# A change to a kernel

A Trainium2 kernel in raw Bass. Each change is traced through the code before it is run; then its result is given, and at the end why.

## The inputs

From the reference program:

~~~python
D_MODEL = 1024
BATCH = 1
SEQ = 512
DEPTH = 1
DEC_BATCH = 8
DEC_SEQ = 1
PAST_LEN = 2048
PAGE_SIZE = 128
H_A = 4
DK_A = 128
DV_A = 128
W_QK_A = H_A * DK_A
W_V_A = H_A * DV_A
C_CONV = 2 * W_QK_A + W_V_A
CONV_W = 4
CHUNK = 64
H_B = 8
HD_B = 64
W_B = H_B * HD_B
MOBA_BLOCK = 256
MOBA_TOPK = 3
Q_BLOCK = 64
ROPE_THETA = 500000.0
ROT_DIM = HD_B // 4
D_FF = 4 * D_MODEL
EPS = 1e-6
SPLIT_SIZES = (C_CONV, W_V_A, H_A, H_A, W_B, W_B, W_B, D_MODEL, D_MODEL)
N_IN = C_CONV + W_V_A + 2 * H_A + 3 * W_B + 2 * D_MODEL
F32 = jnp.float32
kernel_name = 'hybrid_gated_delta_moba_step'
_drawn_inputs = setup_inputs
def setup_inputs(seed: int = 0) -> dict:
    key = jax.random.key(seed)
    keys = jax.random.split(key, 20)
    n_pages = PAST_LEN // PAGE_SIZE
    n_pool = (DEC_BATCH * n_pages * 5) // 4
    def normal(k, shape, scale):
        return jax.random.normal(k, shape, F32) * scale
    def gain(k, shape):
        return 1.0 + normal(k, shape, 0.02)
    perm = jax.random.permutation(keys[4], n_pool)
    page_table = perm[:DEC_BATCH * n_pages].reshape(DEC_BATCH, n_pages).astype(jnp.int32)
    dt = jnp.exp(jax.random.uniform(keys[9], (DEPTH, H_A), F32, math.log(1e-3), math.log(1e-1)))
    return {
        'x_prompt': normal(keys[0], (BATCH, SEQ, D_MODEL), 1.0),
        'x_sample': normal(keys[1], (DEC_BATCH, DEC_SEQ, D_MODEL), 1.0),
        'cache_k': normal(keys[2], (DEPTH, n_pool, PAGE_SIZE, H_B, HD_B), 1.0),
        'cache_v': normal(keys[3], (DEPTH, n_pool, PAGE_SIZE, H_B, HD_B), 1.0),
        'page_table': page_table,
        'state_delta': normal(keys[5], (DEPTH, DEC_BATCH, H_A, DK_A, DV_A), 0.05),
        'state_conv': normal(keys[6], (DEPTH, DEC_BATCH, CONV_W - 1, C_CONV), 1.0),
        'norm1_w': gain(keys[7], (DEPTH, D_MODEL)),
        'w_in': normal(keys[8], (DEPTH, D_MODEL, N_IN), D_MODEL ** -0.5),
        'conv_w': normal(keys[10], (DEPTH, CONV_W, C_CONV), CONV_W ** -0.5),
        'a_log': jnp.log(jax.random.uniform(keys[11], (DEPTH, H_A), F32, 1.0, 16.0)),
        'dt_bias': dt + jnp.log(-jnp.expm1(-dt)),
        'delta_norm_w': gain(keys[12], (DEPTH, DV_A)),
        'w_proj_a': normal(keys[13], (DEPTH, W_V_A, D_MODEL), W_V_A ** -0.5),
        'w_proj_b': normal(keys[14], (DEPTH, W_B, D_MODEL), W_B ** -0.5),
        'w_out': normal(keys[15], (DEPTH, D_MODEL, D_MODEL), D_MODEL ** -0.5),
        'norm2_w': gain(keys[16], (DEPTH, D_MODEL)),
        'w_up': normal(keys[17], (DEPTH, D_MODEL, D_FF), D_MODEL ** -0.5),
        'w_down': normal(keys[18], (DEPTH, D_FF, D_MODEL), D_FF ** -0.5),
        'norm_f_w': gain(keys[19], (D_MODEL,)),
    }
def setup_inputs(seed=0):
    import zlib
    import numpy as np
    out = dict(_drawn_inputs(seed))
    spreads = {}
    factors = {'delta_norm_w': 65.478,
     'norm2_w': 9.353,
     'norm_f_w': 23.397,
     'cache_k': 4.447,
     'cache_v': 4.073}
    for name, (base, spread) in spreads.items():
        noise = np.random.default_rng([zlib.crc32(name.encode()), seed]).standard_normal(out[name].shape)
        drawn = base * np.exp(spread * noise) if base else spread * noise
        out[name] = jnp.asarray(drawn.astype(out[name].dtype))
    for name, factor in factors.items():
        out[name] = (out[name] * factor).astype(out[name].dtype)
    return out
~~~

## The kernel

This version passes the check below. Parts that the changes do not touch are left out, as marked.

~~~python
from contextlib import ExitStack
import numpy as np
import concourse.bass as bass
from concourse import mybir
ALU = mybir.AluOpType
ACT = mybir.ActivationFunctionType
AX = mybir.AxisListType
F32 = mybir.dt.float32
F32R = mybir.dt.float32r
I32 = mybir.dt.int32
U8 = mybir.dt.uint8
P = 128
# ... lines 13 to 20 left out
HA, DA = 4, 128
CC = 3 * HA * DA
# ... lines 23 to 33 left out
NCH = SEQ // CHUNK
NORM_AT, TURN_AT = 0, 2
NA = HB * SEQ // P
# ... lines 37 to 48 left out
K_ID, K_ONE, K_TRI, K_CAUS, K_STRICT, K_INCT, K_LT8, K_ROPE = 0, 128, 256, 384, 512, 640, 768, 832
K_PAGE = K_ROPE + 5 * ROT
K_N = K_PAGE + HB
# ... lines 52 to 70 left out
U_C, U_Z, U_TURN = 13, 25, 7
# ... lines 72 to 76 left out
KEYS_BEFORE = sum(keys_in_unit(u) for u in range(U_C)) + sum(keys_in_step(n) for n in range(NA))
# ... lines 78 to 135 left out
def hybrid_step(nc, const_f, const_m, x_prompt, x_sample, cache_k, cache_v, page_table, state_delta, state_conv,
# ... lines 137 to 144 left out
    with ExitStack() as ctx:
# ... lines 146 to 167 left out
        cf = at("cf", [P, K_N])
# ... lines 169 to 178 left out
        gg = at("gg", [P, 5, HA])
        gt = at("gt", [P, 5, HA])
        gc = at("gc", [P, NCH, HA])
        egc = at("egc", [P, NCH, HA])
        glx = at("glx", [P, NCH, 2 * HA])
        ckb = at("ckb", [P, NCH, HA])
        qks = at("qks", [P, NCH, 2 * HA])
# ... lines 186 to 236 left out
        sq_ = [at("sqb0", [P, HA, DA], F32, r1 + 20480), at("sqb1", [P, HA, DA], F32, r1 + 26624)]
        st = at("st", [P, 2, HA, DA], F32, r1 + 22528)
        tm = at("tm", [P, NCH, CC], F32, r1 + 28672)
# ... lines 240 to 255 left out
        An = at("An", [P, 2, HA, P], F32, d0 + 12288)
        qkt = at("qkt", [P, 2, HA, P], F32, d0 + 16384)
# ... lines 258 to 276 left out
        ps = ctx.enter_context(nc.psum_tensor("ps", [P, 8 * 512], F32))
        def bank(b, n=512, rows=P):
            return ps[0:rows, b * 512:b * 512 + n]
        def unit_ps(b):
            return ps[:, b * 1024 + 256:b * 1024 + 256 + NT]
        ident, ones = cf[:, K_ID:K_ID + P], cf[:, K_ONE:K_ONE + P]
        def sem(name):
            return ctx.enter_context(nc.semaphore(name))
        def bc(ap, shape):
            return ap.broadcast_to(shape)
# ... lines 287 to 289 left out
            "stored", "stored_kv", "stored_cs", "ht_kept", "ht_landed", "id_landed", "wr_landed", "qb_kept", "qb_landed", "qb_rest")]
        x_landed = [x_landed0, x_landed1, x_landed2, x_landed3, x_landed4]
        w_landed = [sem(f"w_landed{i}") for i in range(4)]
        kv_landed = [sem(f"kv_landed{i}") for i in range(4)]
        a_own, v_own, g_own = sem("a_own"), sem("v_own"), sem("g_own")
        w_split_hi, w_split_lo, unit_done = sem("w_split_hi"), sem("w_split_lo"), sem("unit_done")
# ... lines 296 to 302 stand in the diff
            on_ready on_turned on_gated ona_h_out ona_l_out sm_t1 sm_outer sm_outer_out gate_out mix_ready
            mh_out ml_out h_out sq2_out ssum_ready hx_h hx_l rel_out relsq_out uu_ready uh_out ul_out yt_turned
            hw_out yf_sums yf_root yf_inv ys_out ys_done y_act y_dve v_scaled vb_masked vb_turned att_norm att_turned""".split()
        S = {n: sem(n) for n in names}
        once = {
            "vector": """fw_out scr_out masks_out rope_q ba_out sp_in gate_ready gc_out own_out sm_conv z_out0 sm_silu z_out1
                sm_bd z_out2 sm_ms z_out3 ssr_in sm_kq sm_bc sm_dlt sm_oms sel_red bias_ready lg_biased row_sums den_out
# ... lines 310 to 323 left out
        def done(name):
            engine, i = once_at[name]
            return once_sem[engine], i + 1
# ... lines 327 to 347 left out
        def split_high(act, u, base=0):
# ... lines 349 to 352 left out
            act.activation(w_high[:, u % 2], w_raw[:, s], ACT.Copy).then_inc(S_hi, 1)
        def split_low(dve, u, base=0):
            dve.wait_ge(S_hi, base + (u + 1))
            dve.tensor_tensor(w_low[:, u % 2], w_raw[:, u % 4], w_high[:, u % 2].bitcast(F32),
                              ALU.subtract).then_inc(S_lo, 1)
# ... lines 358 to 388 left out
        def _(sp):
            sp.dma_start(cf[:, 0:P], const_f[:, 0:P]).then_inc(id_landed, 16)
# ... lines 391 to 395 left out
            sp.dma_start(cf[:, P:], const_f[:, P:]).then_inc(c_landed, 16)
            sp.dma_start(cmf[:], const_m.rearrange("p (a l c) -> p a l c", a=2, l=LEVELS)).then_inc(c_landed, 16)
            sp.dma_start(alog[:], bc(a_log, [P, HA])).then_inc(c_landed, 16)
            sp.dma_start(dtb[:], bc(dt_bias, [P, HA])).then_inc(c_landed, 16)
# ... lines 400 to 441 left out
            def value_groups(b):
                for r in range(8):
                    sp.wait_ge(S["pv_done"], b * 8 + (r - 3))
# ... lines 445 to 449 left out
            for r in range(8):
                if r < 4:
                    sp.wait_ge(S["k_red"], GROUPS - 3 + r)
                else:
                    sp.wait_ge(S["pv_done"], r - 3)
# ... lines 455 to 489 left out
        def _(g):
            g.wait_ge(qb_landed, 16)
            link = Link(g, g_own)
            rope = cf[:, K_ROPE:K_PAGE].rearrange("p (t c) -> p t c", t=5)
            def rotate(x, cos, sin, tmp):
# ... lines 495 to 499 left out
                link(g.tensor_tensor(x1, tmp[0], tmp[1], ALU.subtract))
                return g.tensor_tensor(x2, tmp[2], tmp[3], ALU.add)
            def rotate_keys():
# ... lines 503 to 506 left out
                c4 = [bc(rope[:, 0:4, o:o + HALF].rearrange("p t (o d) -> p t o d", o=1), [P, 4, HB, HALF])
                      for o in (0, HALF)]
                rotate(x, c4[0], c4[1], [tmp[0][:, :, 0:8], tmp[0][:, :, 8:16], tmp[1][:, :, 0:8], tmp[1][:, :, 8:16]])\
                    .then_inc(S["rope_k"], 1)
            def rotate_new_key():
                g.wait_ge(S["mts_out"], 8)
                x = mts[:, WB:2 * WB].rearrange("b (h d) -> b h d", d=DB)
                cs = [bc(rope[0:NS, 4:5, o:o + HALF], [NS, HB, HALF]) for o in (0, HALF)]
                rotate(x, cs[0], cs[1], [t[0:NS, :].rearrange("b (h d) -> b h d", d=HALF) for t in (s1, s2, s3, s4)])\
# ... lines 516 to 521 stand in the diff
                behind[taken + 1] = u + 3
                taken += keys_in_unit(u)
            for n in range(NA):
                if n and n % 2 == 0:
                    behind[taken + keys_in_step(n)] = U_C + 2 + n // 2
                taken += keys_in_step(n)
            for b in range(NS):
                for r in range(8):
                    if b * 8 + r == 8:
                        g.wait_ge(qb_rest, 16)
# ... lines 532 to 537 stand in the diff
                    g.tensor_tensor(ring[:, r % 4], ring[:, r % 4], bc(qb[:, b:b + 1, :], [P, 2, WB]), ALU.mult)\
                        .then_inc(S["k_prod"], 1)
            def by_head(ap):
                return ap.rearrange("p (h d) -> p h d", h=HA)
# ... lines 542 to 547 stand in the diff
                        g.wait_ge(*done("gate_ready"))
                        g.wait_ge(S["tm_out"], 12)
                    g.tensor_tensor(vv, vv, wide(beta[:, c]), ALU.mult).then_inc(S["v_scaled"], 1)
                    g.wait_ge(S["q_turned"], c + 1)
                    g.wait_ge(S["qg_scaled"], c + 1)
                    g.wait_ge(S["k_scaled"], c + 1)
                    g.wait_ge(S["gl_out"], c + 1)
# ... lines 555 to 560 stand in the diff
        @block.scalar
        def _(act):
            A = act.activation
            link = Link(act, a_own)
            act.dma_start(wr[R_N1:R_N1 + 8, :], norm1_w[0].rearrange("(t p) -> t p", p=P)).then_inc(wr_landed, 16)
            act.dma_start(wr[R_N2:R_N2 + 8, :], norm2_w[0].rearrange("(t p) -> t p", p=P)).then_inc(wr_landed, 16)
# ... lines 567 to 571 left out
            for i, t in enumerate(TILES):
                n = P if t < 4 else NS
                act.wait_ge(x_landed[t], 16)
                A(junk[0:n, :], xin[0:n, t, :], ACT.Square, scale=DM ** -0.5, accum_out=ss[0:n, t:t + 1])\
                    .then_inc(S["x_squares"], 1)
                act.wait_ge(S["x_squares"], i + 1)
                A(rstd[0:n, t:t + 1], ss[0:n, t:t + 1], ACT.Sqrt, bias=eps[0:n]).then_inc(S["x_roots"], 1)
            act.wait_ge(S["xn_ready"], 1)
            A(xh[:, :, SEQ:NT], xn[:, 0, 0:KT * NS].rearrange("p (k b) -> p k b", k=KT), ACT.Copy)\
                .then_inc(S["xh_out"], 1)
            split_high(act, 0)
            for half in range(2):
                act.wait_ge(S["y_turned"], 3 + 2 * half)
                for i, k in enumerate(SPLIT_ORDER):
                    act.wait_ge(S["xl_out"], KT * half + max(i, 1))
                    A(token_half(xh[:, k], half), turned_half(k, half), ACT.Copy,
                      scale=fw[:, R_N1 + k:R_N1 + k + 1]).then_inc(S["xh_out"], 1)
            split_high(act, 1)
            def kept_raw(i):
# ... lines 591 to 593 left out
                A(ht[:, 4 * part:4 * part + 4, t * P:t * P + n],
                  bank(7).rearrange("p (k c) -> p k c", k=4)[:, :, 0:n], ACT.Copy).then_inc(S["ht_out"], 1)
            def turned_out(m):
# ... lines 597 to 601 left out
                A(dst, src, ACT.Copy).then_inc(S["mt_out"], 1)
            def conv_turned_out(j):
                act.wait_ge(S["tm_turned"], j + 1)
                A(tm[:, :, j * P:(j + 1) * P], turn_bank.rearrange("p (t c) -> p t c", t=4), ACT.Copy)\
# ... lines 606 to 608 left out
            def head_out(n):
                act.wait_ge(S["qk_turned"], n + 1)
                A((qt if n < 4 else kt)[:, n % 4], bank(7), ACT.Copy, scale=ATT_SCALE if n < 4 else 1.0)\
                    .then_inc(S["qk_out"], 1)
            for u, (kind, j, _) in enumerate(UNITS1[:U_C]):
                split_high(act, u + 2)
                act.wait_ge(unit_done, u + 1)
                if kind in "qkv":
# ... lines 617 to 619 left out
                    A(mq[:, m % 2], mix_ps(u), ACT.Copy).then_inc(unit_out, 1)
                    if kind == "v":
                        act.wait_ge(unit_out, u + 1)
                        A(vnew_s[:, j], mq[:, m % 2, SEQ:NT], ACT.Copy).then_inc(S["vn_out"], 1)
                        act.wait_ge(S["vn_out"], j + 1)
                else:
                    A(baf[:], unit_ps(u % 2)[0:8, :], ACT.Copy).then_inc(unit_out, 1)
# ... lines 627 to 636 left out
                if u == 7:
                    act.wait_ge(*done("ba_out"))
                    A(beta[:], ba[:, :, 0:HA], ACT.Tanh, scale=0.5).then_inc(*did("sig_out"))
# ... lines 640 to 642 left out
                    A(gt[:], gt[:], ACT.Ln, bias=1.0).then_inc(*did("sp_out"))
                if U_TURN <= u:
                    head_out(u - U_TURN + u // 12)
                if u == 12:
                    act.wait_ge(*done("gc_out"))
                    A(egc[:], gc[:], ACT.Exp).then_inc(*did("egc_out"))
            def conv_taps(m):
# ... lines 650 to 654 left out
                A(tail[:, m], woven_ps(m)[:, SEQ - 3:NT], ACT.Copy).then_inc(unit_out, 1)
# ... lines 656 to 659 left out
            def z_tanh(m):
                act.wait_ge(unit_done, U_C + m + 1)
                A(zs[:, m - NC12], woven_ps(m), ACT.Tanh, scale=0.5).then_inc(unit_out, 1)
            def turned_probs(n):
                act.wait_ge(S["pt_turned"], n + 1)
                if n >= 2:
                    act.wait_ge(S["att_pv"], n - 1)
                M = (n // HB + 1) * P
                A(probt[:, n % 2, 0:M], bank(6, M), ACT.Copy).then_inc(S["pt_out"], 1)
# ... lines 669 to 675 left out
            def attention_high(c):
# ... lines 677 to 679 left out
                A(onb_h[:, :, c * P:(c + 1) * P], turn_bank.rearrange("p (t c) -> p t c", t=4),
                  ACT.Copy).then_inc(S["onb_h_out"], 1)
# ... lines 682 to 690 left out
            for n in range(NA):
# ... lines 692 to 706 left out
                if n == 24:
                    A(eg8[:], gg[0:NS, 4, :], ACT.Exp).then_inc(*did("sm_eg"))
# ... lines 709 to 714 left out
                if n >= 24 and n % 2 == 0:
                    c = (n - 24) // 2
                    if c:
                        act.wait_ge(S["sq_red"], c)
                    else:
                        act.wait_ge(S["tm_out"], 8)
                    A(sqc[:].rearrange("p a d -> p (a d)"), tm[:, c, 0:2 * HA * DA], ACT.Square).then_inc(S["sq_out"], 1)
# ... lines 722 to 730 left out
            act.wait_ge(*done("ssr_in"))
            A(qks[:], qks[:], ACT.Sqrt)
# ... lines 733 to 735 left out
            act.wait_ge(S["att_pv"], NA)
# ... lines 737 to 741 left out
            def gate(n):
# ... lines 743 to 748 left out
                A((gate_a if n < 8 else gate_b)[:, n % 8], gate_ps(n), ACT.Tanh, scale=0.5).then_inc(S["gate_out"], 1)
                split_high(act, u + 2)
            gate(0)
            def by_head(ap):
                return ap.rearrange("p (h c) -> p h c", h=HA)
            filled = delta_fill()
            for i, (stage, c) in enumerate(delta_order()):
                p, rep = c % 2, c // 2
                lv = int(stage[-1]) if stage[-1].isdigit() else 0
# ... lines 758 to 769 stand in the diff
                    act.wait_ge(S["ktr_turned"], c + 1)
                    A(Em[:, p], Y, ACT.Copy).then_inc(S["kt_out"], 1)
                elif stage == "start":
                    act.wait_ge(S["e_turned"], c + 1)
                    A(Em[:, p], Y, ACT.Copy).then_inc(S["e_out"], 1)
                    act.wait_ge(S["qg_turned"], c + 1)
                    A(qgt[:, p], X, ACT.Copy).then_inc(S["qgt_out"], 1)
                elif stage.startswith("left"):
                    act.wait_ge(S[f"lv_q{p}"], n_lv)
                    A(sq_[p][:], X, ACT.Copy).then_inc(S[f"lv_q_out{p}"], 1)
                elif stage == "inverse_k":
                    act.wait_ge(S["wt_sums"], c + 1)
                    A(Dm[:, p], X, ACT.Copy).then_inc(S["wt_out"], 1)
                elif stage == "new_v":
                    act.wait_ge(S["vn_sums"], c + 1)
                    A(An[:, p], Y, ACT.Copy).then_inc(S["vn_new"], 1)
                elif stage == "new_state":
                    act.wait_ge(S["o_sums"], c + 1)
                    A(sq_[p][:], Y, ACT.Square).then_inc(S["osq_out"], 1)
                elif stage == "normalise":
                    act.wait_ge(S["on_ms"], c + 1)
                    A(on_st[:, p], on_st[:, p], ACT.Sqrt).then_inc(S["on_root"], 1)
                elif stage == "keep_out":
# ... lines 793 to 795 left out
                    A(ona_h[:, :, c * P:(c + 1) * P], An[:, p], ACT.Copy).then_inc(S["ona_h_out"], 1)
                for what, k in filled[i]:
# ... lines 798 to 805 left out
                    elif what == "sm_oh":
                        act.wait_ge(*done("sm_on"))
                        A(ona_h[:, :, SEQ:NT], sn[:].rearrange("p (h b) -> p h b", h=HA), ACT.Copy).then_inc(*did("sm_oh"))
                    elif what == "lg_exp":
                        act.wait_ge(*done("lg_biased"))
                        A(lg[:], lg[:], ACT.Exp, scale=ATT_SCALE).then_inc(*did("lg_exp"))
                        A(own[:], own[:], ACT.Exp, scale=ATT_SCALE).then_inc(*did("own_exp"))
                    elif what == "tail_out":
                        act.wait_ge(*done(f"tail_turned{k}"))
                        act.wait_ge(S["k_prod"], GROUPS)
                        A(cst[:, 512 * k:512 * k + 512], bank(7, 512, 3 + NS), ACT.Copy).then_inc(*did(f"tail_out{k}"))
# ... lines 817 to 822 left out
            act.wait_ge(S["ona_l_out"], NCH)
            act.dma_start(state[:], state_delta[0].rearrange("b h d e -> d (b h) e")).then_inc(st_landed, 16)
            act.wait_ge(S["sm_t1"], 2)
            link(A(dlt[:], bank(4, DA, 32), ACT.Copy))
            A(knt[:], bank(5, DA, 32), ACT.Copy).then_inc(*did("sm_t1o"))
# ... lines 828 to 830 left out
            A(onb_h[:, :, SEQ:NT], s4[:, 0:32].rearrange("p (c b) -> p c b", c=4), ACT.Copy).then_inc(*did("os_h"))
            gate(15)
            for j in range(8):
                split_high(act, U_MERGE + j + 2)
                act.wait_ge(S["mix_ready"], j + 1)
                A(mh[:, j], mx_[:], ACT.Copy, scale=0.5).then_inc(S["mh_out"], 1)
            for j in range(8):
# ... lines 838 to 842 left out
                A(xh[:, j], ht[:, j], ACT.Copy, scale=fw[:, R_N2 + j:R_N2 + j + 1]).then_inc(S["hx_h"], 1)
            def mlp(g, last=False):
                for i in range(16):
                    if 1 <= i <= 8:
                        act.wait_ge(S["uu_ready"], g * 8 + i)
                        A(mh[:, i - 1], uu[:, (i - 1) % 2], ACT.Copy).then_inc(S["uh_out"], 1)
# ... lines 849 to 855 left out
                    if last and i >= 8:
# ... lines 857 to 861 left out
                        A(hw[:, j], ht[:, j], ACT.Copy, scale=fw[:, R_NF + j:R_NF + j + 1]).then_inc(S["hw_out"], 1)
# ... lines 863 to 867 left out
            A(ys[:], ps[0:NS, 2048:2048 + DM], ACT.Copy).then_inc(S["ys_out"], 1)
            act.wait_ge(S["yf_sums"], 1)
            A(rstd[:, 0:4], ps[:, 0:4], ACT.Sqrt, bias=eps[:], scale=1.0 / DM).then_inc(S["yf_root"], 1)
            A(rstd[0:NS, 4:5], ps[0:NS, 4:5], ACT.Sqrt, bias=eps[0:NS], scale=1.0 / DM).then_inc(S["yf_root"], 1)
            act.wait_ge(S["yf_inv"], 2)
            for i, (t, turned, first) in enumerate(((0, 3, 1024), (2, 4, 2048))):
                act.wait_ge(S["yt_turned"], turned)
                A(yy[:, t], ps[:, first:first + DM], ACT.Copy, scale=rstd[:, t:t + 1]).then_inc(S["y_act"], 1)
# ... lines 876 to 878 left out
        def _(v):
# ... lines 880 to 900 left out
            TT(xl[:, :, SEQ:NT], xn[:, 0, 0:KT * NS].rearrange("p (k b) -> p k b", k=KT),
               xh[:, :, SEQ:NT].bitcast(F32), ALU.subtract).then_inc(S["xl_out"], 1)
            split_low(v, 0)
            for half in range(2):
                for i, k in enumerate(SPLIT_ORDER):
                    v.wait_ge(S["xh_out"], KT * half + i + 2)
                    STT(token_half(xl[:, k], half), turned_half(k, half), fw[:, R_N1 + k:R_N1 + k + 1],
                        token_half(xh[:, k], half).bitcast(F32), ALU.mult, ALU.subtract).then_inc(S["xl_out"], 1)
# ... lines 909 to 968 left out
            for u, (kind, j, _) in enumerate(UNITS1[:U_C]):
# ... lines 970 to 987 left out
                if u == 10:
                    v.wait_ge(*done("gc_sums"))
                    v.tensor_copy(gc[:].rearrange("p c h -> p (c h)"), bank(7, NCH * HA)).then_inc(*did("gc_out"))
                if u == 6:
                    link(TT(gg[:], ba[:, :, HA:], bc(dtb[:].rearrange("p (o h) -> p o h", o=1), [P, 5, HA]), ALU.add))
                    link(TS(gt[:], gg[:], -1.0, None, ALU.mult))
                    TT(gt[:], gg[:], gt[:], ALU.max).then_inc(*did("sp_in"))
# ... lines 995 to 1005 left out
            def attention_low(c):
                v.wait_ge(S["onb_h_out"], c + 1)
                TT(onb_l[:, :, c * P:(c + 1) * P], turn_bank.rearrange("p (t c) -> p t c", t=4),
                   onb_h[:, :, c * P:(c + 1) * P].bitcast(F32), ALU.subtract).then_inc(S["onb_l_out"], 1)
            def normalise_rows(q_t):
# ... lines 1011 to 1016 left out
                v.wait_ge(S["att_pv"], HB * (q_t + 1))
                TT(att_n[:].rearrange("p (h d) -> p h d", h=HB), rows_bank.rearrange("p (h d) -> p h d", h=HB),
                   bc(rrs[:].rearrange("p (h o) -> p h o", o=1), [P, HB, DB]), ALU.mult).then_inc(S["att_norm"], 1)
# ... lines 1020 to 1034 left out
            for n in range(NA):
# ... lines 1036 to 1050 left out
                if n == 25:
# ... lines 1052 to 1056 left out
                    v.tensor_reduce(cvs[:], xp4[:], AX.X, ALU.add).then_inc(*did("sm_conv"))
# ... lines 1058 to 1060 left out
                if n == 29:
# ... lines 1062 to 1066 left out
                    TT(bd64[:, 32:64].rearrange("r (b h) -> r b h", b=NS),
                       bc(beta[0:NS, 4:5, :], [NS, NS, HA]), eye3, ALU.mult).then_inc(*did("sm_bd"))
# ... lines 1069 to 1071 left out
                if n >= 25 and n % 2:
                    c = (n - 25) // 2
                    v.wait_ge(S["sq_out"], c + 1)
                    v.tensor_reduce(qks[:, c], sqc[:], AX.X, ALU.add).then_inc(S["sq_red"], 1)
# ... lines 1076 to 1081 left out
            v.wait_ge(S["sq_red"], NCH)
            TS(qks[:], qks[:], EPS, None, ALU.add).then_inc(*did("ssr_in"))
# ... lines 1084 to 1120 left out
            def new_low():
                v.wait_ge(*done("sm_oh"))
                TT(ona_l[:, :, SEQ:NT], sn[:].rearrange("p (h b) -> p h b", h=HA), ona_h[:, :, SEQ:NT].bitcast(F32),
                   ALU.subtract).then_inc(*did("sm_onl"))
            def reduce_pages():
                for half in range(2):
                    v.wait_ge(S["sel_turned"], half + 1)
                    src = bank(6 + half).rearrange("p (b l) -> p b l", b=4)
                    link(v.tensor_reduce(s1[:, 4 * half:4 * half + 4], src, AX.X, ALU.max))
                    ins = v.tensor_reduce(s1[:, 8 + 4 * half:12 + 4 * half], src, AX.X, ALU.add)
# ... lines 1131 to 1134 left out
            def select_blocks():
# ... lines 1136 to 1142 left out
                s_m = bc(sc.rearrange("b h (o m) -> b h o m", o=1), [NS, HB, NBLK, NBLK])
                s_n = bc(sc.rearrange("b h (n o) -> b h n o", o=1), [NS, HB, NBLK, NBLK])
# ... lines 1145 to 1148 left out
                before = bc(cf[0:NS, K_LT8:K_LT8 + 64].rearrange("b (o n) -> b o n", o=1), [NS, HB, 64])
# ... lines 1150 to 1152 left out
                link(v.tensor_reduce(sel[:], gcmp[:].rearrange("b (n m) -> b n m", m=NBLK), AX.X, ALU.add))
# ... lines 1154 to 1156 left out
                link(v.tensor_reduce(s2[0:NS, 0:HB], blk[:, 0, :].rearrange("b (h n) -> b h n", h=HB), AX.X, ALU.max))
                link(TT(s2[0:NS, 0:HB], s2[0:NS, 0:HB], own[:], ALU.max))
                link(TT(sel[:].rearrange("b (h n) -> b h n", h=HB), sel[:].rearrange("b (h n) -> b h n", h=HB),
                        bc(s2[0:NS, 0:HB].rearrange("b (h o) -> b h o", o=1), [NS, HB, NBLK]), ALU.subtract))
                link(v.tensor_copy(pair[:, 0], bc(sel[:].rearrange("b (n o) -> b n o", o=1), [NS, 64, 2])))
                link(TT(own[:], own[:], s2[0:NS, 0:HB], ALU.subtract))
                TT(bd8[:], bc(pmt[:, 0:1, :], [NS, NS, P]), bc(eye.rearrange("r (b o) -> r b o", o=1), [NS, NS, P]),
# ... lines 1164 to 1168 left out
            def sum_rows():
                v.wait_ge(*done("lg_exp"))
                link(v.tensor_reduce(s1[:], lg[:].rearrange("p b h g -> p (b h) g"), AX.X, ALU.add))
                v.wait_ge(*done("own_exp"))
                TT(s2[0:NS, :].rearrange("r (b h) -> r b h", b=NS),
                   bc(own[:].rearrange("r (o h) -> r o h", o=1), [NS, NS, HB]),
                   bc(eye.rearrange("r (b o) -> r b o", o=1), [NS, NS, HB]), ALU.mult).then_inc(*did("row_sums"))
# ... lines 1176 to 1179 left out
            def wide(ap):
                return bc(ap.rearrange("p (h o) -> p h o", o=1), [P, HA, DA])
            def rows(ap):
                return bc(ap.rearrange("p (o c) -> p o c", o=1), [P, HA, P])
            def head4(ap):
                return ap.rearrange("p (h d) -> p h d", h=HA)
            page_rows = cf[:, K_PAGE:K_PAGE + HB]
            def mask_values(b):
                v.wait_ge(S["pv_done"], 8 * (b + 1))
                if b:
                    v.wait_ge(S["vb_turned"], b)
                TT(vb[:].rearrange("r (h d) -> r h d", d=DB), bank(6).rearrange("r (h d) -> r h d", d=DB),
                   bc(page_rows.rearrange("r (h o) -> r h o", o=1), [P, HB, DB]), ALU.mult).then_inc(S["vb_masked"], 1)
            filled = delta_fill()
            for i, (stage, c) in enumerate(delta_order()):
                p, rep = c % 2, c // 2
                lv = int(stage[-1]) if stage[-1].isdigit() else 0
                n_lv = (LEVELS - 1) * rep + lv
# ... lines 1198 to 1228 stand in the diff
                    v.copy_predicated(Dm[:, p], rows(cm[:, 0, 0]), An[:, p]).then_inc(S["d_ready"], 1)
                elif stage.startswith("right"):
                    if lv == 1:
                        v.wait_ge(S["e_out"], c + 1)
                        v.wait_ge(S["e_turned"], c + 1)
                    v.wait_ge(S[f"lv_e{p}"], n_lv)
                    v.copy_predicated(Em[:, p], rows(cm[:, 1, lv]), Y)\
                        .then_inc(S[f"lv_e_out{p}"], 1)
                    if lv < LEVELS - 1:
                        v.wait_ge(S[f"lv_d{p}"], (LEVELS - 2) * rep + lv)
                        v.copy_predicated(Dm[:, p], rows(cm[:, 0, lv]), X)\
                            .then_inc(S[f"lv_d_out{p}"], 1)
                elif stage == "new_state":
                    v.wait_ge(S["s_sums"], c + 1)
                    if c == 0:
                        v.tensor_copy(st[:, 1], X).then_inc(S["s_out"], 1)
                    else:
                        v.wait_ge(S["s_out"], c)
                        v.wait_ge(S["gl_out"], c + 1)
                        v.wait_ge(S["o_sums"], c)
                        for h in range(HA):
                            ins = STT(st[:, (c + 1) % 2, h], st[:, c % 2, h], glx[:, c, h:h + 1],
                                      X[:, h], ALU.mult, ALU.add)
                        ins.then_inc(S["s_out"], 1)
                elif stage == "normalise":
                    v.wait_ge(S["osq_out"], c + 1)
                    link(v.tensor_reduce(on_st[:, p], sq_[p][:], AX.X, ALU.add))
                    TS(on_st[:, p], on_st[:, p], 1.0 / DA, EPS, ALU.mult, ALU.add).then_inc(S["on_ms"], 1)
                elif stage == "turn_out":
                    v.wait_ge(S["on_root"], c + 1)
                    link(v.reciprocal(on_st[:, p], on_st[:, p]))
                    TT(sq_[p][:], Y, wide(on_st[:, p]), ALU.mult).then_inc(S["on_ready"], 1)
                elif stage == "keep_out":
                    v.wait_ge(S["on_turned"], c + 1)
                    for h in range(HA):
                        ins = STT(An[:, p, h], Y[:, h], fw[:, R_DN:R_DN + 1],
# ... lines 1265 to 1267 left out
                    TT(ona_l[:, :, c * P:(c + 1) * P], An[:, p], ona_h[:, :, c * P:(c + 1) * P].bitcast(F32),
                       ALU.subtract).then_inc(S["ona_l_out"], 1)
                for what, n in filled[i]:
                    if what == "key":
                        reduce_keys(KEYS_BEFORE + n, 1)
# ... lines 1273 to 1336 left out
            TT(onb_l[:, :, SEQ:NT], s4[:, 0:32].rearrange("p (c b) -> p c b", c=4), onb_h[:, :, SEQ:NT].bitcast(F32),
               ALU.subtract).then_inc(*did("os_l"))
            split_low(v, U_MERGE + 1)
            for j in range(8):
# ... lines 1341 to 1352 left out
                STT(ml[:, j], mx_[:], 0.5, mh[:, j].bitcast(F32), ALU.mult, ALU.subtract).then_inc(S["ml_out"], 1)
# ... lines 1354 to 1407 left out
        def _(pe):
            mm, tr = pe.matmul, pe.transpose
# ... lines 1410 to 1414 left out
            for i, t in enumerate(TILES):
# ... lines 1416 to 1423 left out
                if t == 4:
                    pe.wait_ge(wr_landed, 16 * 5)
                    tr(ps[:, 1024:1024 + R_N], wr[:], cf[0:R_N, K_ID:K_ID + R_N]).then_inc(*did("fw_turned"))
# ... lines 1427 to 1463 left out
            def turn_conv(j):
# ... lines 1465 to 1467 left out
                pe.wait_ge(S["pt_out"], 2 * j + 4)
# ... lines 1469 to 1548 left out
            def turn_probs(n):
                pe.wait_ge(S["att_exp"], n + 1)
                if n >= 1:
                    pe.wait_ge(S["pt_out"], n)
                else:
                    pe.wait_ge(S["mts_out"], 12)
                if n % HB == TURN_AT + 1 and n >= HB:
                    pe.wait_ge(S["onb_l_out"], n // HB)
# ... lines 1557 to 1563 left out
            def pv_prompt(n):
                q_t, h = divmod(n, HB)
                pe.wait_ge(S["pt_out"], n + 1)
# ... lines 1567 to 1571 left out
                last.then_inc(S["att_pv"], 1)
            def turn_rows_out(q_t):
                pe.wait_ge(S["att_norm"], q_t + 1)
                pe.wait_ge(S["pt_out"], min(NA, HB * (q_t + 1) + TURN_AT + 1))
                turn4(6, [att_n[:, t * P:(t + 1) * P] for t in range(4)]).then_inc(S["att_turned"], 1)
            def sum_new_rows():
                pe.wait_ge(*done("sm_sq"))
                pe.wait_ge(S["pt_out"], 31)
                mm(bank(6, 64), ones, sn2[:], start=True, stop=True).then_inc(*did("sm_sums"))
# ... lines 1581 to 1618 left out
            def state_products(b):
# ... lines 1620 to 1623 left out
                for h in range(HA):
                    n = b * HA + h
                    last = mm(bank(7, 192)[:, 128 + 2 * n:130 + 2 * n], state_b[:, h], kq[:, n], start=True, stop=True,
# ... lines 1627 to 1629 left out
            def sum_outputs():
                pe.wait_ge(*done("sm_osq"))
                mm(bank(7, 32), ones, sn[:], start=True, stop=True).then_inc(*did("sm_osum"))
            def turn_scores():
                pe.wait_ge(S["k_red"], GROUPS)
                pe.wait_ge(S["onb_l_out"], 4)
                pe.wait_ge(*done("tail_out2"))
                for b in range(NS):
                    last = tr(bank(6 + b // 4)[:, (b % 4) * P:(b % 4 + 1) * P], lg[:, b].rearrange("p h g -> p (h g)"),
                              ident)
                    if b % 4 == 3:
                        last.then_inc(S["sel_turned"], 1)
# ... lines 1642 to 1645 left out
            def spread_bias():
                pe.wait_ge(*done("bias_ready"))
                for i in range(2):
                    last = mm(bank(6 + i), cf[0:NS, K_ONE:K_ONE + P],
                              bd8[:, 4 * i:4 * i + 4, :].rearrange("r b n -> r (b n)"), start=True, stop=True)
                last.then_inc(*did("bias_sums"))
            def sum_weights():
                pe.wait_ge(*done("row_sums"))
                mm(bank(7, 64), ones, s1[:], start=True, stop=False, skip_group_check=True)
                mm(bank(7, 64), cf[0:NS, K_ONE:K_ONE + P], s2[0:NS, :], start=False, stop=True, skip_group_check=True)
                mm(bank(7, 128)[:, 64:128], cf[0:NS, K_ONE:K_ONE + P], s2[0:NS, :], start=True, stop=True,
                   skip_group_check=True).then_inc(*did("den_sums"))
            def turn_values(b):
# ... lines 1659 to 1661 left out
                for c in range(4):
                    last = mm(bank(7)[:, 4 * b + c:4 * b + c + 1], vb[:, c * P:(c + 1) * P],
                              cf[:, K_ONE:K_ONE + 1], start=True, stop=True, skip_group_check=True)
                last.then_inc(S["vb_turned"], 1)
            def value_round(n):
# ... lines 1667 to 1671 left out
                for g in (2 * n, 2 * n + 1):
                    pe.wait_ge(kv_landed[g % 4], 32 * (2 * NS + g // 4 + 1))
                    for i in range(2):
                        strip = 2 * (g % 2) + i
                        last = mm(bank(6)[32 * strip:32 * strip + 32, :],
                                  lg[:, b].rearrange("p h (s r) -> p r (h s)", r=4)[:, part],
                                  ring[:, g % 4, i, :], start=(part == 0), stop=(part == 3), skip_group_check=True)
                    last.then_inc(S["pv_done"], 1)
            def heads(out, pairs):
                for h in range(HA):
                    for i, (left, right) in enumerate(pairs):
                        last = mm(out[:, h * P:(h + 1) * P], left(h), right(h), start=(i == 0),
                                  stop=(i == len(pairs) - 1), skip_group_check=True)
                return last
# ... lines 1686 to 1690 left out
            for i, (stage, c) in enumerate(delta_order()):
                p, rep = c % 2, c // 2
                lv = int(stage[-1]) if stage[-1].isdigit() else 0
                n_lv = (LEVELS - 1) * rep + lv
                X, Y = slot_banks(p)
# ... lines 1696 to 1707 stand in the diff
                    pe.wait_ge(S["gl_in"], c + 1)
                    pe.wait_ge(S["dec_in"], 2 * c + 2)
                    turn_heads(X, part(0)).then_inc(S["q_turned"], 1)
                    pe.wait_ge(S["k_scaled"], c + 1)
                    if c >= 2:
                        pe.wait_ge(S["on_gated"], c - 1)
                    turn_heads(Y, part(1)).then_inc(S["ktr_turned"], 1)
                elif stage == "products":
                    pe.wait_ge(S["kt_out"], c + 1)
                    heads(Y, [(lambda h: Em[:, p, h], lambda h: Em[:, p, h])]).then_inc(S["kk_sums"], 1)
                    heads(X, [(lambda h: Em[:, p, h], lambda h: Dm[:, p, h])]).then_inc(S["qk_sums"], 1)
                elif stage == "start":
# ... lines 1720 to 1723 left out
                    turn_heads(X, [sq_[p][:, h] for h in range(HA)]).then_inc(S["qg_turned"], 1)
                elif stage.startswith("left"):
# ... lines 1726 to 1731 left out
                    heads(X, [(lambda h: An[:, p, h], lambda h: Em[:, p, h])]).then_inc(S[f"lv_q{p}"], 1)
                elif stage.startswith("right"):
                    pe.wait_ge(S[f"lv_q_out{p}"], n_lv)
                    heads(Y, [(lambda h: Dm[:, p, h], lambda h: sq_[p][:, h])]).then_inc(S[f"lv_e{p}"], 1)
                    if lv < LEVELS - 1:
                        heads(X, [(lambda h: sq_[p][:, h], lambda h: Dm[:, p, h])]).then_inc(S[f"lv_d{p}"], 1)
                elif stage == "inverse_k":
                    pe.wait_ge(S[f"lv_e_out{p}"], (LEVELS - 1) * (rep + 1))
                    pe.wait_ge(S["k_ready"], c + 1)
                    heads(X, [(lambda h: tm[:, c, 512 + h * P:512 + (h + 1) * P], lambda h: Em[:, p, h])])\
                        .then_inc(S["wt_sums"], 1)
                elif stage == "new_v":
# ... lines 1744 to 1748 left out
                    heads(Y, [(lambda h: Em[:, p, h], lambda h: tm[:, c, 1024 + h * P:1024 + (h + 1) * P])]
                          + with_state).then_inc(S["vn_sums"], 1)
                elif stage == "new_state":
                    pe.wait_ge(S["vn_new"], c + 1)
                    heads(X, [(lambda h: tm[:, c, h * P:(h + 1) * P], lambda h: An[:, p, h])]).then_inc(S["s_sums"], 1)
                    from_state = [(lambda h: qgt[:, p, h], lambda h: st[:, c % 2, h])] if c else []
                    heads(Y, from_state + [(lambda h: qkt[:, p, h], lambda h: An[:, p, h])])\
                        .then_inc(S["o_sums"], 1)
                elif stage == "turn_out":
                    pe.wait_ge(S["on_ready"], c + 1)
                    turn_heads(Y, [sq_[p][:, h] for h in range(HA)]).then_inc(S["on_turned"], 1)
                for what, k in filled[i]:
# ... lines 1761 to 1772 left out
                    elif what == "bias":
# ... lines 1774 to 1894 left out
~~~

## The check

Each version is built for the chip and then run in the instruction-level simulator with its race detector on. The run must end, and the outputs must be finite and agree with the reference within bounds. A version can fail by a data race, a semaphore race, a deadlock, NaN or inf, wrong values, a read of memory that it has not written, or a refusal by the build. The simulator fills memory that was never written with NaN and refuses most reads of bytes that still belong to an earlier tile. The race detector takes semaphore waits and drains, with what follows from them, as order. Queue order serves between TensorE's matmuls and transposes, except in the row-tile case below; on another engine it does not order a compute instruction's write after an earlier compute instruction's read, whatever the distance. It also counts as data races, when nothing orders them, two engines on one PSUM bank and 32-partition quadrant, reads included; two matmuls from different row tiles of one tiling mode into one bank and quadrant; and two Pool instructions in which different Q7 cores both read or both write the same 16 partitions, the cores being counted from each operand's start partition. A wait on an engine's compute instruction covers its earlier compute instructions. Most reads of SBUF or PSUM bytes last written under another tensor's name are refused, padding included.

## Change 1, to the kernel above

~~~diff
--- before.py
+++ after.py
@@ -296,7 +296,7 @@
         unit_out = sem("unit_out")
         names = """x_squares eps_set x_roots y_ready y_turned ht_turned ht_out xn_ready xh_out xl_out mq_turned mt_out mts_out vn_out rope_k
             k_prod k_red tap_out conv_out th_out silu_out tm_turned tm_out qk_turned qk_out att_sums att_max att_exp pt_turned
-            pt_out att_pv onb_h_out onb_l_out sel_turned pv_done sq_out sq_red gu_ready gb_sums
+            pt_out att_pv onb_h_out onb_l_out sel_turned pv_done sq_out sq_red gb_sums
             dec_in dec_n dec_t gl_in gl_out q_scaled qg_scaled k_scaled k_ready q_turned qt_out qg_turned
             qgt_out ktr_turned kt_out kk_sums an_ready qk_sums qkt_ready d_ready e_turned e_out lv_q0 lv_q1 lv_q_out0 lv_q_out1
             lv_e0 lv_e1 lv_e_out0 lv_e_out1 lv_d0 lv_d1 lv_d_out0 lv_d_out1 wt_sums wt_out vn_sums vn_new o_sums s_sums s_out osq_out on_ms on_root
@@ -516,6 +516,13 @@
                     .then_inc(S["rope_k"], 1)
                 g.wait_ge(S["rope_k"], 3)
                 g.tensor_tensor(otmp[:], mts[:, 0:WB], mts[:, WB:2 * WB], ALU.mult).then_inc(S["rope_k"], 1)
+            def upper_decays(c):
+                p = c % 2
+                g.wait_ge(S["dec_n"], c + 1)
+                if c >= 2:
+                    g.wait_ge(S["o_sums"], c - 1)
+                g.tensor_tensor(qkt[:, p], An[:, p], bc(cf[:, K_TRI:K_TRI + P].rearrange("p (o t) -> p o t", o=1), [P, HA, P]),
+                                ALU.mult).then_inc(S["dec_t"], 1)
             behind = {}
             taken = 0
             for u in range(U_C):
@@ -532,6 +539,8 @@
                         rotate_keys()
                     if b * 8 + r == 10:
                         rotate_new_key()
+                    if b * 8 + r in (KEYS_BEFORE + 2, KEYS_BEFORE + 5):
+                        upper_decays((b * 8 + r - KEYS_BEFORE) // 3)
                     if b * 8 + r in behind and b:
                         g.wait_ge(S_lo, behind[b * 8 + r])
                     g.wait_ge(kv_landed[r % 4], b * 64 + 32 * (r // 4 + 1))
@@ -542,6 +551,8 @@
             def wide(ap):
                 return bc(ap.rearrange("p (h o) -> p h o", o=1), [P, HA, DA])
             for stage, c in delta_order():
+                if stage == "decays" and c >= 2:
+                    upper_decays(c)
                 if stage == "turn":
                     q, k, vv = (by_head(tm[:, c, i * 512:(i + 1) * 512]) for i in range(3))
                     if c == 0:
@@ -555,6 +566,12 @@
                     link(g.tensor_tensor(q, k, wide(glx[:, c, HA:]), ALU.mult))
                     g.wait_ge(S["ktr_turned"], c + 1)
                     g.tensor_tensor(k, k, wide(ckb[:, c]), ALU.mult).then_inc(S["k_ready"], 1)
+                    if c < 2:
+                        q, k = (by_head(tm[:, c + 2, i * 512:(i + 1) * 512]) for i in range(2))
+                        g.wait_ge(S["q_scaled"], c + 2)
+                        g.tensor_tensor(q, q, wide(qks[:, c + 2, 0:HA]), ALU.mult).then_inc(S["q_scaled"], 1)
+                        g.wait_ge(S["k_scaled"], c + 2)
+                        g.tensor_tensor(k, k, wide(qks[:, c + 2, HA:]), ALU.mult).then_inc(S["k_scaled"], 1)
             g.wait_ge(S["ys_out"], 1)
             g.wait_ge(S["yf_inv"], 2)
             g.tensor_tensor(ys[:], ys[:], bc(rstd[0:NS, 4:5], [NS, DM]), ALU.mult).then_inc(S["ys_done"], 1)
@@ -758,12 +775,17 @@
                 n_lv = (LEVELS - 1) * rep + lv
                 X, Y = (by_head(b) for b in slot_banks(p))
                 if stage == "decays":
-                    act.wait_ge(S["dec_in"], 2 * c + 1)
-                    A(An[:, p], An[:, p], ACT.Exp).then_inc(S["dec_n"], 1)
+                    act.wait_ge(S["gb_sums"], c + 1)
+                    if c >= 2:
+                        act.wait_ge(S["ona_l_out"], c - 1)
+                    A(glx[:, c, 0:HA], X[:, :, P - 1], ACT.Copy).then_inc(S["dec_in"], 1)
+                    for h in range(HA):
+                        last = A(An[:, p, h], X[:, h], ACT.Abs, scale=-1.0, bias=gc[:, c, h:h + 1])
+                    last.then_inc(S["dec_in"], 1)
+                    act.wait_ge(S["dec_in"], 2 * c + 2)
+                    A(An[:, p], An[:, p], ACT.Exp, scale=-1.0).then_inc(S["dec_n"], 1)
                     act.wait_ge(S["gl_in"], c + 1)
                     A(glx[:, c], glx[:, c], ACT.Exp).then_inc(S["gl_out"], 1)
-                    act.wait_ge(S["dec_in"], 2 * c + 2)
-                    A(qkt[:, p], qkt[:, p], ACT.Exp).then_inc(S["dec_t"], 1)
                 elif stage == "turn":
                     act.wait_ge(S["q_turned"], c + 1)
                     A(Dm[:, p], X, ACT.Copy).then_inc(S["qt_out"], 1)
@@ -1198,31 +1220,23 @@
                 q, k = (head4(tm[:, c, i * 512:(i + 1) * 512]) for i in range(2))
                 X, Y = (head4(x) for x in slot_banks(p))
                 if stage == "sums":
-                    TT(sq_[p][:], wide(gg[:, c]), rows(cf[:, K_TRI:K_TRI + P]), ALU.mult).then_inc(S["gu_ready"], 1)
-                    TT(q, q, wide(qks[:, c, 0:HA]), ALU.mult).then_inc(S["q_scaled"], 1)
-                    TT(k, k, wide(qks[:, c, HA:]), ALU.mult).then_inc(S["k_scaled"], 1)
+                    if c < 2:
+                        TT(q, q, wide(qks[:, c, 0:HA]), ALU.mult).then_inc(S["q_scaled"], 1)
+                        TT(k, k, wide(qks[:, c, HA:]), ALU.mult).then_inc(S["k_scaled"], 1)
                 elif stage == "decays":
-                    v.wait_ge(S["gb_sums"], c + 1)
-                    gb4 = X
-                    link(TT(An[:, p], wide(gc[:, c]), gb4, ALU.subtract))
-                    TT(An[:, p], An[:, p], rows(cf[:, K_STRICT:K_STRICT + P]), ALU.add).then_inc(S["dec_in"], 1)
-                    last = gb4[:, :, P - 1]
-                    link(v.tensor_copy(glx[:, c, 0:HA], last))
-                    TT(glx[:, c, HA:], last, gc[:, c], ALU.subtract).then_inc(S["gl_in"], 1)
-                    link(TT(qkt[:, p], gb4, wide(gc[:, c]), ALU.subtract))
-                    TT(qkt[:, p], qkt[:, p], rows(cf[:, K_INCT:K_INCT + P]), ALU.add).then_inc(S["dec_in"], 1)
+                    v.wait_ge(S["dec_in"], 2 * c + 1)
+                    TT(glx[:, c, HA:], glx[:, c, 0:HA], gc[:, c], ALU.subtract).then_inc(S["gl_in"], 1)
                     v.wait_ge(S["q_scaled"], c + 1)
                     TT(sq_[p][:], q, wide(egc[:, c]), ALU.mult).then_inc(S["qg_scaled"], 1)
                 elif stage == "products":
                     v.wait_ge(S["kt_out"], c + 1)
                     v.wait_ge(S["kk_sums"], c + 1)
-                    v.wait_ge(S["dec_n"], c + 1)
+                    v.wait_ge(S["dec_t"], c + 1)
                     for h in range(HA):
                         ins = STT(An[:, p, h], Y[:, h], nbeta[:, c, h:h + 1], An[:, p, h],
                                   ALU.mult, ALU.mult)
                     ins.then_inc(S["an_ready"], 1)
                     v.wait_ge(S["qk_sums"], c + 1)
-                    v.wait_ge(S["dec_t"], c + 1)
                     TT(qkt[:, p], X, qkt[:, p], ALU.mult).then_inc(S["qkt_ready"], 1)
                     link(v.tensor_copy(Dm[:, p], rows(ident)))
                     v.wait_ge(S["an_ready"], c + 1)
@@ -1696,12 +1710,12 @@
                 def part(i):
                     return [tm[:, c, i * 512 + h * P:i * 512 + (h + 1) * P] for h in range(HA)]
                 if stage == "sums":
-                    pe.wait_ge(S["gu_ready"], c + 1)
                     if c >= 2:
                         pe.wait_ge(S["s_out"], c - 1)
                     elif c == 0:
+                        pe.wait_ge(*done("ssr_in"))
                         pe.wait_ge(S["gate_out"], 1)
-                    mm(X, ones, sq_[p][:].rearrange("p h c -> p (h c)"), start=True, stop=True)\
+                    heads(X, [(lambda h: bc(gg[:, c, h:h + 1], [P, P]), lambda h: cf[:, K_TRI:K_TRI + P])])\
                         .then_inc(S["gb_sums"], 1)
                 elif stage == "turn":
                     pe.wait_ge(S["q_scaled"], c + 1)
~~~

### Trace

1. The diff, hunk by hunk.
- Names: `gu_ready` is dropped.
- Pool `upper_decays(c)`: reads `An[:, p]` and the K_TRI part of `cf`, writes `qkt[:, p]`, waits dec_n and o_sums, increments dec_t.
- Pool key loop: calls it at KEYS_BEFORE+2 and +5.
- Pool stage loop: calls it at "decays" for c >= 2; at "turn" for c < 2 it scales `tm[:, c+2]` q and k.
- ScalarE "decays": Copy into `glx`, four Abs into `An`, Exp; it now increments dec_in.
- VectorE "sums", "decays", "products": the mask adds go, q/k scaling remains for c < 2, dec_t is awaited earlier.
- TensorE "sums": four matmuls with `gg` broadcast as stationary; waits ssr_in instead of gu_ready.

2. Is the cumulative sum in X unchanged? Formerly ones.T @ (gg·TRI); now lhsT is gg[s,h] repeated over 128 columns against TRI, so out[m,t] = sum_s gg[s,h]·TRI[s,t], the same number. Four matmuls cover columns 0:128 to 384:512 of one bank, each a closed group on its own columns. By the Trainium skill's PSUM page, first_mm clears bits and not data, so earlier heads survive. `gg` is written by VectorE well before ssr_in, so the new wait covers it. The stationary operand has a zero step within the row; partitions come from dim 0, which is legal.

3. Do the values survive without K_STRICT and K_INCT? ScalarE computes |gc_s − gb_t|, then exp of its negative. With cumulative log decay falling, the lower half equals exp(gc_s−gc_t) and the upper half exp(gc_t−gc_s); everything is at most 1 and finite. Pool multiplies by TRI[s,t], one for s <= t, giving the old inclusive transposed decay.

4. `An` now keeps a nonzero diagonal and upper half. Does that leak? `Dm` is the identity with `An` copied through `cm[:, 0, 0]`. Each "left" forms An.T @ Em, "right" forms Dm.T @ that, and only positions of the level's mask are copied. With Dm and Em block diagonal, block (1,2) is D1.T·A21.T·E2, so only the lower block A21 takes part. For level 0 the mask must choose sub-diagonal entries of 2x2 blocks, as the masked doubling requires. The upper entries fall outside every copied block, so no value changes.

5. dec_in counts. For c=0 the Copy gives 1 and the last Abs gives 2; for c=2, 5 and 6; for c=3, 7 and 8. All increments are ScalarE's. VectorE waits 2c+1 and reads `glx[:, c, 0:HA]`; TensorE "turn" waits 2c+2 before overwriting X, which covers all the ScalarE reads. ScalarE waits 2c+2 before the in-place Exp. gl_in precedes the Exp on `glx`, so VectorE's read is over. `gc` reached ScalarE through gc_out at u == 12. No count can be met by a different increment.

6. Who may still hold `An[:, p]` when Abs writes it? For c=2 the wait is ona_l_out >= 1, and that VectorE instruction is the last reader of chunk 0's `An`. It also reads `ona_h`, which ScalarE's Copy from `An` produced. TensorE's reads came before on_turned. For c=0 and 1, gb_sums stands behind ssr_in and gate_out 1, covering VectorE to ssr_in and ScalarE through the first gate. What aliases the d0 offsets is in lines left out.

7. Can VectorE overwrite `An` under Pool's read? "products" now has `v.wait_ge(S["dec_t"], c + 1)` before the STT loop; dec_t fires on Pool completion and itself implies dec_n. The later `qkt` multiply is behind the same wait. Pool's `qkt` write for c=2 waits o_sums 1, TensorE's read of chunk 0; for c=3, o_sums 2. That closes the reuse.

8. q_scaled and k_scaled. VectorE takes each to 1 and 2. Pool at turn 0 waits 2, makes 3; at turn 1 waits 3, makes 4. TensorE turn 2 wants 3, turn 3 wants 4. Mixed engines raise no doubt, since Pool's increment is ordered after VectorE's second. Waiting for 2 also covers VectorE's work on `qks` before it, and ssr_in follows the squares that read `tm`. Pool's later rewrite of q in turn 2 waits q_turned 3, behind TensorE's wait for its scaling.

9. X reuse at "sums". For c=2, s_out >= 1 is VectorE's last read of chunk 0's X; ScalarE's wt_out read came before new_v. For c=1 no new wait exists; formerly gu_ready 2 stood there. TensorE's waits at c=0 carry over to it. VectorE's reads after ssr_in lie in lines left out; `rows_bank` is covered by the att_norm wait in `turn_rows_out`. `sq_` is now first written in "decays", behind dec_in and so behind gb_sums. This closes on the printed lines.

10. Deadlock through the key loop? Pool stops before product KEYS_BEFORE+2 for dec_n 1. That needs ScalarE "decays" 0 and TensorE "sums" 0, which need ssr_in and gate_out 1, not later products. VectorE "products" 0 needs dec_t 1; Pool gets there after products +0 and +1, whose ring slots were freed by reductions before the delta phase. For chunk 1, product +4 needs a slot freed by the reduction of key +0, a delta fill. "sums" 1 adds no TensorE wait of its own. The exact fill positions and the number of keys left are in lines left out; nothing printed forms a cycle.

11. Later stages. "decays" 2 on ScalarE waits for keep_out 0 on VectorE. The former VectorE code wrote `An` in both places, so keep_out 0 must precede decays 2 in `delta_order`. Pool decays 2 waits o_sums 1, earlier than keep_out 0. VectorE decays 2 needs q_scaled 3 from Pool's turn 0, also earlier.

12. Engine legality: Pool touches only SBUF (`An`, `qkt`, `tm`, `qks`, `cf`); ScalarE reads PSUM X, allowed. Abs takes a [P,1] bias and scale −1. The Trainium skill's ScalarE page lists abs as a filler in every table set, so it raises no missing-function concern.

13. Weighing: no certain fault appears. The riskiest access is VectorE's in-place write of `An` in "products" beside Pool's read, closed by the moved dec_t wait. The residual risk is the unseen fill order against the two fixed key positions. The forecast is a pass.

Verdict before the run: it passes the check (chance of passing: 75 in 100).

### Result

The version passed the check. It also gave the right result on a Trainium2 chip.

## Why change 1 passed

A near version failed with a data race:

~~~text
PsumBankConflict: PSUM bank conflict (core 0): Activation READ(ps) and the earlier DVE READ(ps) both use PSUM bank 2, partitions 0-31, and nothing orders them: the earlier instruction is DVE instruction #308 and engine Activation is only synchronized with DVE instructions through #299.
Prior Instruction I-5250 : DVE TensorCopy wait:S[gb_sums]>=1 out=[dt.float32@glx_77_set:[[32, 128], [1, 4]]] in=[dt.float32@ps_set+1151:[[4096, 128], [128, 4]]]  update:S[v_own]++1
[cut]
~~~

From that version to this one:

~~~diff
--- before.py
+++ after.py
@@ -779,8 +779,9 @@
                     if c >= 2:
                         act.wait_ge(S["ona_l_out"], c - 1)
+                    A(glx[:, c, 0:HA], X[:, :, P - 1], ACT.Copy).then_inc(S["dec_in"], 1)
                     for h in range(HA):
                         last = A(An[:, p, h], X[:, h], ACT.Abs, scale=-1.0, bias=gc[:, c, h:h + 1])
                     last.then_inc(S["dec_in"], 1)
-                    act.wait_ge(S["dec_in"], c + 1)
+                    act.wait_ge(S["dec_in"], 2 * c + 2)
                     A(An[:, p], An[:, p], ACT.Exp, scale=-1.0).then_inc(S["dec_n"], 1)
                     act.wait_ge(S["gl_in"], c + 1)
@@ -1224,9 +1225,6 @@
                         TT(k, k, wide(qks[:, c, HA:]), ALU.mult).then_inc(S["k_scaled"], 1)
                 elif stage == "decays":
-                    v.wait_ge(S["gb_sums"], c + 1)
-                    gb4 = X
-                    last = gb4[:, :, P - 1]
-                    link(v.tensor_copy(glx[:, c, 0:HA], last))
-                    TT(glx[:, c, HA:], last, gc[:, c], ALU.subtract).then_inc(S["gl_in"], 1)
+                    v.wait_ge(S["dec_in"], 2 * c + 1)
+                    TT(glx[:, c, HA:], glx[:, c, 0:HA], gc[:, c], ALU.subtract).then_inc(S["gl_in"], 1)
                     v.wait_ge(S["q_scaled"], c + 1)
                     TT(sq_[p][:], q, wide(egc[:, c]), ALU.mult).then_inc(S["qg_scaled"], 1)
@@ -1723,5 +1721,5 @@
                     pe.wait_ge(S["q_scaled"], c + 1)
                     pe.wait_ge(S["gl_in"], c + 1)
-                    pe.wait_ge(S["dec_in"], c + 1)
+                    pe.wait_ge(S["dec_in"], 2 * c + 2)
                     turn_heads(X, part(0)).then_inc(S["q_turned"], 1)
                     pe.wait_ge(S["k_scaled"], c + 1)
~~~

The place that could break most easily is X in "decays". Change 1 has ScalarE read the whole of X for the four `ACT.Abs` instructions, while VectorE still needs column P-1 of each head. In the kernel before it only VectorE read X in that stage, so no second reader met it there.

This version keeps one reader. ScalarE takes the column itself with `A(glx[:, c, 0:HA], X[:, :, P - 1], ACT.Copy)`. VectorE waits `S["dec_in"], 2 * c + 1` and subtracts from `glx` in SBUF. TensorE waits 2c+2 before turning into X.

The near version left `link(v.tensor_copy(glx[:, c, 0:HA], last))` on VectorE. That copy and ScalarE's Abs were both released by gb_sums. The message prints the copy: `wait:S[gb_sums]>=1`, so chunk 0, at offset 1151 = 2·512 + 127, bank 2. It says Activation was synchronized with DVE only through #299, before #308. The cut message does not name the ScalarE instruction; in the printed "decays" stage of the near version, the four Abs are ScalarE's only reads of X.

The deciding rule stands in the message and on the Trainium skill's PSUM page: two engines may not use one bank and quadrant unordered, reads included.

The trace in hindsight. The forecast was right. Step 5 comes nearest to the cause: VectorE "reads `glx[:, c, 0:HA]`" after 2c+1, and 2c+2 covers ScalarE's reads of X. The trace never asked whether two engines read X's bank at once. Step 12 tested ScalarE's PSUM read only for legality, and step 13 named `An` in "products" as the riskiest access.

Step 4 rested on unprinted masks, step 6 on unprinted aliases, step 9 on left-out VectorE reads, step 10 on the fill order, and step 11 on an inferred `delta_order`. The pass settles these for the checked run.

To carry over. When a change moves part of a PSUM read from VectorE to ScalarE, list every remaining read of that bank and quadrant on the other engine: two reads there released by the same semaphore still conflict unless something orders one after the other or one takes the value from SBUF.
